# A change to a kernel

A Trainium2 kernel in raw Bass. Each change is traced through the code before it is run; then its result is given, and at the end why.

## The inputs

From the reference program:

~~~python
D_MODEL = 1024
BATCH = 1
SEQ = 2048
DEPTH = 1
D_MIX = 2 * D_MODEL
GROUP_W = D_MIX // 4
HEAD_DIM = 64
N_HEADS_DIFF = GROUP_W // (2 * HEAD_DIM)
DIFF_V_DIM = 2 * HEAD_DIM
N_HEADS_SB = GROUP_W // HEAD_DIM
N_HEADS_FOX = GROUP_W // HEAD_DIM
N_HEADS_MEM = 4
MEM_HEAD_DIM = GROUP_W // N_HEADS_MEM
MEM_LEN = 256
NUM_BUCKETS = 32
MAX_DISTANCE = 128
BLOCK_Q = 128
EPS = 1e-6
NEG = -1e30
COL_SIZES = (GROUP_W, GROUP_W, GROUP_W, GROUP_W, GROUP_W, GROUP_W, GROUP_W, GROUP_W, GROUP_W, N_HEADS_FOX, GROUP_W, D_MIX)
D_IN_PROJ = sum(COL_SIZES)
COL_SPLITS = tuple(int(c) for c in np.cumsum(COL_SIZES)[:-1])
kernel_name = 'hybrid_diff_stickbreak_fox_mem_block'
_drawn_inputs = setup_inputs
def setup_inputs(seed: int = 0) -> dict:
    key = jax.random.key(seed)
    ks = jax.random.split(key, 12)
    f32 = jnp.float32
    x = jax.random.normal(ks[0], (BATCH, SEQ, D_MODEL), f32)
    mem = jax.random.normal(ks[1], (BATCH, MEM_LEN, D_MODEL), f32)
    w_in = jax.random.normal(ks[2], (DEPTH, D_MODEL, D_IN_PROJ), f32) * D_MODEL ** -0.5
    b_forget = jax.random.uniform(ks[3], (DEPTH, N_HEADS_FOX), f32, minval=1.0, maxval=4.0)
    w_mem_kv = jax.random.normal(ks[4], (DEPTH, D_MODEL, 2 * GROUP_W), f32) * D_MODEL ** -0.5
    w_out = jax.random.normal(ks[5], (DEPTH, D_MIX, D_MODEL), f32) * D_MIX ** -0.5
    pre_norm = 1.0 + 0.05 * jax.random.normal(ks[6], (DEPTH, D_MODEL), f32)
    post_norm = 1.0 + 0.05 * jax.random.normal(ks[7], (DEPTH, D_MODEL), f32)
    mem_norm = 1.0 + 0.05 * jax.random.normal(ks[8], (DEPTH, D_MODEL), f32)
    diff_lambda = 0.1 * jax.random.normal(ks[9], (DEPTH, 4, HEAD_DIM), f32)
    diff_head_norm = 1.0 + 0.05 * jax.random.normal(ks[10], (DEPTH, DIFF_V_DIM), f32)
    rel_bias = 0.5 * jax.random.normal(ks[11], (NUM_BUCKETS, N_HEADS_DIFF), f32)
    return {'x': x, 'mem': mem, 'w_in': w_in, 'b_forget': b_forget, 'w_mem_kv': w_mem_kv,
            'w_out': w_out, 'pre_norm': pre_norm, 'post_norm': post_norm, 'mem_norm': mem_norm,
            'diff_lambda': diff_lambda, 'diff_head_norm': diff_head_norm, 'rel_bias': rel_bias}
def setup_inputs(seed=0):
    import zlib
    import numpy as np
    out = dict(_drawn_inputs(seed))
    spreads = {}
    factors = {'mem_norm': 8.0, 'diff_lambda': 4.915, 'b_forget': 2.778, 'diff_head_norm': 8.0}
    for name, (base, spread) in spreads.items():
        noise = np.random.default_rng([zlib.crc32(name.encode()), seed]).standard_normal(out[name].shape)
        drawn = base * np.exp(spread * noise) if base else spread * noise
        out[name] = __import__('jax').numpy.asarray(drawn.astype(out[name].dtype))
    for name, factor in factors.items():
        out[name] = (out[name] * factor).astype(out[name].dtype)
    return out
~~~

## The kernel

This version passes the check below. Parts that the changes do not touch are left out, as marked.

~~~python
from contextlib import ExitStack
import concourse.bass as bass
import numpy as np
from concourse import mybir
ALU = mybir.AluOpType
ACT = mybir.ActivationFunctionType
AX_X = mybir.AxisListType.X
F32 = mybir.dt.float32
F16 = mybir.dt.float16
BF16 = mybir.dt.bfloat16
P = 128
HEAD_DIM = 64
GROUP_W = 512
PAIR_W = 128
UNITS = GROUP_W // PAIR_W
# ... lines 16 to 20 left out
W_SCALE = 64.0
GATE_MIN = -41.0
BANK = 512
# ... lines 24 to 28 left out
S_BANKS, T_BANKS, J_BANKS, PT_RING, ROWS = 3, 2, 2, 4, 4
Q, K, V, G = range(4)
HK, HQ, LQ, LK = range(4)
COL_FORGET = 9 * GROUP_W
HEADS_FOX = GROUP_W // HEAD_DIM
# ... lines 34 to 37 left out
        self.kind, self.group, self.slot, self.scale = kind, group, slot, scale
        base = 3 * GROUP_W * group
        self.col = {Q: base, K: base + GROUP_W, V: base + 2 * GROUP_W, G: COL_GATE + GROUP_W * group}
# ... lines 41 to 43 left out
UNIT = [
# ... lines 45 to 59 left out
class Plan:
# ... lines 61 to 110 left out
    def value_stream(self):
        for g in range(self.n_steps):
# ... lines 113 to 115 left out
            for q in range(len(todo) + MIX_LAG):
                if q < len(todo):
                    if diff and q + 1 < len(todo):
                        yield "combine", g, todo[q + 1]
                    yield "turn", g, todo[q]
                if q >= MIX_LAG:
                    r = q - MIX_LAG
                    yield "mix", g, todo[r], r == 0, r == len(todo) - 1
    def end_stream(self):
        for g in range(self.n_steps):
            yield "take", g
            if UNIT[self.steps[g][0]].kind == "diff":
                yield "variance", g
                yield "root", g
            yield "post", g
            yield "y", g
    def gate_stream(self):
        for g, (t, i) in enumerate(self.steps):
            if i == 0:
                yield "convert", (t, G)
            yield from self.project("g", t, G, g)
            yield "gate", g
# ... lines 138 to 144 stand in the diff
        for t in range(1, len(UNIT)):
            yield "convert", (t, V)
            yield "convert", (t, Q)
            yield "convert", (t, K)
            wide = [("qk", t, kind, c) for c in range(chunks) for kind in (Q, K)]
            early = [("v", t, V, i) for i in range(self.nt)]
            own = EARLY_V[t] * self.nt // 16
            for q, job in enumerate(wide):
                yield from self.project(*job)
                yield "halves", job
                for v in early[q * own // len(wide):(q + 1) * own // len(wide)]:
                    yield from self.project(*v)
                    yield "halves", v
# ... lines 158 to 163 stand in the diff
            yield "part", (what, t, kind, index), k, k + step
    def allowed(self, op):
        what, a = op[0], op[1]
        done = self.done
        if what in ("part", "halves") and (self.open or a) != a:
# ... lines 169 to 177 left out
        if what == "exp":
            return UNIT[self.steps[a][0]].kind != "stick" or ("log", op[2][0]) in done
# ... lines 180 to 191 left out
        if what in ("variance", "post"):
# ... lines 193 to 205 left out
        return next(n for n, r, c, _ in self.chunks[g] if r == m and c == k0 * P)
    def estimate(self, op):
# ... lines 208 to 217 left out
        what, a = op[0], op[1]
        kind = UNIT[self.steps[a][0]].kind if isinstance(a, int) else None
# ... lines 220 to 259 left out
        elif what == "part":
            job, k0, k1 = op[1:]
            each = 0.64 if job[0] == "qk" else 0.17
            unit = self.steps[job[3]][0] if job[0] == "g" else job[1]
# ... lines 264 to 286 left out
    def order(self):
# ... lines 288 to 295 left out
        while heads:
# ... lines 297 to 308 left out
            _, name, op, clock, new = best
# ... lines 310 to 322 left out
    def target(self, t):
        first, last = self.first_chunk[t - 1], self.last_chunk[t - 1]
# ... lines 325 to 328 left out
        what, a = op[0], op[1]
# ... lines 330 to 380 left out
def build(nc, x, mem, w_in, b_forget, w_mem_kv, w_out, pre_norm, post_norm, mem_norm,
          diff_lambda, diff_head_norm, rel_bias, pick, dmask, out):
    _, SEQ, D = x.shape
    KT = D // P
    NT = SEQ // P
    NC = SEQ // BANK
    D_MIX = w_out.shape[1]
    YT = D_MIX // P
    MEM_T = mem.shape[1] // P
    MEM_LEN = mem.shape[1]
    DIST_W = pick.shape[1]
    plan = Plan(SEQ, KT)
    assert D == KT * P and MEM_T == 2 and KT * P <= 1024
    y_dram = nc.dram_tensor("y_halves", (2, D_MIX, SEQ), F16, kind="Internal").ap()
# ... lines 395 to 399 left out
    w_cols = w_in[0].rearrange("(k p) n -> p k n", p=P)
    w_mem_cols = w_mem_kv[0].rearrange("(k p) n -> p k n", p=P)
    w_out_rows = w_out[0].rearrange("(k p) n -> k p n", p=P)
    with ExitStack() as ctx:
        def sb(name, shape, dt):
            return ctx.enter_context(nc.sbuf_tensor(name, shape, dt))
        def sem(name):
            return ctx.enter_context(nc.semaphore(name))
        s_bank = [ctx.enter_context(nc.psum_tensor(f"scores{b}", [P, BANK], F32)) for b in range(S_BANKS)]
        t_bank = [ctx.enter_context(nc.psum_tensor(f"turned{b}", [P, BANK], F32)) for b in range(T_BANKS)]
# ... lines 410 to 412 left out
        hT = big[:, 0:2 * KT * SEQ].rearrange("p (h k s) -> p h k s", h=2, k=KT)
        wo = big[:, 0:2 * YT * D].rearrange("p (h k n) -> p h k n", h=2, k=YT)
        st_len = max(6 * SEQ, 5 * 2 * D)
        stack_flat = sb("stack", [P, st_len], F16)
        stack = stack_flat[:, 0:6 * SEQ].rearrange("p (a s) -> p a s", a=6)
        planes = sb("planes", [P, 4, max(SEQ, KT * MEM_LEN)], F16)
# ... lines 419 to 421 left out
        ws = sb("ws", [P, 2, KT * P], F32)
# ... lines 423 to 450 left out
        gain = sb("gain", [P, 2, KT], F32)
        eps = sb("eps", [P, 1], F32)
        one = sb("one", [P, 1], F32)
        TILES = MEM_T + NT
# ... lines 455 to 457 left out
        tile_banks = [(s_bank[0], s_bank[1]), (t_bank[0], t_bank[1])]
        memT = planes[:, 0:2, 0:KT * MEM_LEN].rearrange("p h (k s) -> p h k s", k=KT)
        HALF = KT // 2
        km_sb = values[1][:, 0:4].rearrange("p a b c -> p (a b c)").rearrange("p (h s) -> p h s", h=2)
        vm_sb = values[0][:, 0:1].rearrange("p a b c -> p (a b) c")
        f_w = turned[:, 0].rearrange("p a b -> p (a b)")[:, 0:2 * KT * HEADS_FOX] \
            .rearrange("p (h k n) -> p h k n", h=2, k=KT)
        f_wf = junk[:, 0:KT * HEADS_FOX]
        pick_sb = stack_flat[0:BUCKETS, 0:2 * DIST_W].bitcast(F32)
        dmask_sb = stack_flat[0:UNITS, 2 * DIST_W:4 * DIST_W].bitcast(F32)
        rel_sb = stack_flat[0:BUCKETS, 4 * DIST_W:4 * DIST_W + 2 * UNITS].bitcast(F32)
        dist_sb = stack_flat[0:UNITS, 4 * DIST_W + 16:6 * DIST_W + 16].bitcast(F32)
        lam_sb = stack_flat[:, 6 * DIST_W + 16:6 * DIST_W + 16 + 8 * HEAD_DIM].bitcast(F32)
        b_sb = sc[0:HEADS_FOX, 15:16]
        fl = [rows[0:HEADS_FOX, r, 0:SEQ] for r in range(4)]
        c_parts = planes[0:HEADS_FOX, 0:3, 0:SEQ].bitcast(BF16)
        tile_in = [sem(f"tile_in{b}") for b in range(3)]
        consts_in, pool_made, consts_made = sem("consts_in"), sem("pool_made"), sem("consts_made")
        root_ready, norm_step, tile_n, tile_t, tile_g, tile_hi, tile_done = (
            sem(n) for n in ("root_ready", "norm_step", "tile_n", "tile_t", "tile_g", "tile_hi", "tile_done"))
        mw_in = [sem(f"mw_in{b}") for b in range(2)]
        mw_hi, mw_ready, mj_full, mj_hi, mj_done = (
            sem(n) for n in ("mw_hi", "mw_ready", "mj_full", "mj_hi", "mj_done"))
        m_stored = [sem(f"m_stored{b}") for b in range(2)]
        f_full, f_step, f_act, lam_step, lam_exp, lam_done, pre_stored, dist_full, dist_ready, near_stored = (
# ... lines 483 to 488 stand in the diff
        def mem_first(s):
            return sum(mem_count(r) for r in range(s))
        def km_view(n):
# ... lines 492 to 494 left out
        def mem_out(n):
            s, t = MEM_JOBS[n]
            if s < UNITS:
                return j_bank[n % 2][:, 0:MEM_LEN], km_view(n)
            return j_bank[n % 2][:, 0:P], vm_view(n)
        def mem_high(act, n):
            act.wait_ge(mj_full, n + 1)
            if n >= 2:
                act.wait_ge(m_stored[n % 2], 16 * (n // 2))
            src, dst = mem_out(n)
            nc.scalar.activation(dst[:, 0], src, ACT.Copy, scale=1.0 / W_SCALE).then_inc(mj_hi, 1)
        def mem_low(dve, n):
            dve.wait_ge(mj_hi, n + 1)
            src, dst = mem_out(n)
            nc.vector.scalar_tensor_tensor(dst[:, 1], src, 1.0 / W_SCALE, dst[:, 0], op0=ALU.mult,
                                           op1=ALU.subtract).then_inc(mj_done, 1)
        def junk_lam(a):
            return y_f[:, a, 0:HEAD_DIM]
        with nc.Block() as block:
            @block.sync
            def _(sp):
                def load_tile(a):
                    src = mem[0, a * P:(a + 1) * P, :] if a < MEM_T else x[0, (a - MEM_T) * P:(a - MEM_T + 1) * P, :]
                    if a >= 3:
                        sp.wait_ge(tile_n, a - 2)
                    sp.dma_start(x_in[a % 3], src).then_inc(tile_in[a % 3], 16)
# ... lines 521 to 524 left out
                sp.dma_start(b_sb, b_forget[0].rearrange("(h a) -> h a", a=1)).then_inc(consts_in, 16)
# ... lines 526 to 528 left out
                sp.dma_start(lam_sb, diff_lambda[0].rearrange("a d -> (a d)").partition_broadcast(P)) \
                    .then_inc(consts_in, 16)
                sp.dma_start(head_gain[:, :], diff_head_norm[0].partition_broadcast(P)).then_inc(consts_in, 16)
                sp.dma_start(f_wf.rearrange("p (k n) -> p k n", k=KT),
# ... lines 533 to 543 stand in the diff
                for h in range(UNITS):
                    sp.dma_start(near_dram[h], bass.AP(dist_dram.tensor, h * DIST_W, [[1, P], [1, 2 * P]])) \
                        .then_inc(pre_stored, 16)
                sp.wait_ge(f_step, F_STEPS)
                for part in range(3):
                    sp.dma_start(c_dram[part], c_parts[:, part, :]).then_inc(pre_stored, 16)
                for b in range(2):
                    sp.wait_ge(m_stored[b], 16 * len(MEM_JOBS) // 2)
                sp.wait_ge(pre_stored, 16 * (3 + UNITS))
            @block.gpsimd
            def _(pool):
# ... lines 555 to 564 left out
                for n, (s, t) in enumerate(MEM_JOBS):
# ... lines 566 to 568 left out
                    else:
                        pool.dma_start(vm_dram[t, s - UNITS], vm_view(n)).then_inc(m_stored[n % 2], 16)
            @block.scalar
            def _(act):
                nc.scalar.preload_act_table_set("natural_log_exp_and_others")
                act.wait_ge(consts_made, 6)
                def root(a):
# ... lines 576 to 581 left out
                    nc.scalar.activation(sc[:, 2 + a % 2:3 + a % 2], sc[:, a % 2:a % 2 + 1], ACT.Ln,
                                         scale=1.0 / D, bias=eps[:, :]).then_inc(norm_step, 1)
                    act.wait_ge(norm_step, 3 * a + 2)
                    nc.scalar.activation(sc[:, 4 + a % 2:5 + a % 2], sc[:, 2 + a % 2:3 + a % 2], ACT.Exp,
                                         scale=-0.5).then_inc(norm_step, 1)
                def high(a):
# ... lines 588 to 590 left out
                    else:
                        dst = hT[:, 0, :, (a - MEM_T) * P:(a - MEM_T + 1) * P]
                    nc.scalar.copy(dst, x_g[a % 2].rearrange("p (k s) -> p k s", k=KT)).then_inc(tile_hi, 1)
                for a in range(TILES):
                    root(a)
                    if a >= 1:
                        high(a - 1)
                high(TILES - 1)
# ... lines 599 to 621 stand in the diff
                nc.vector.memset(one[:, :], 1.0).then_inc(consts_made, 1)
                nc.vector.memset(ones3[:, :], 1.0).then_inc(consts_made, 1)
                dve.wait_ge(pool_made, 6)
                nc.vector.tensor_copy(ident_b[:, :], ident[:, :]).then_inc(consts_made, 1)
# ... lines 626 to 630 left out
                nc.vector.tensor_scalar(f_w[:, 0], f_wf.rearrange("p (k n) -> p k n", k=KT), W_SCALE, None,
                                        ALU.mult).then_inc(consts_made, 1)
                dve.wait_ge(consts_made, 8)
                nc.vector.scalar_tensor_tensor(f_w[:, 1], f_wf.rearrange("p (k n) -> p k n", k=KT), W_SCALE,
                                               f_w[:, 0], op0=ALU.mult, op1=ALU.subtract).then_inc(consts_made, 1)
                for a in range(2):
                    nc.vector.tensor_tensor_reduce(
                        out=junk_lam(a), in0=lam_sb[:, 2 * a * HEAD_DIM:(2 * a + 1) * HEAD_DIM],
                        in1=lam_sb[:, (2 * a + 1) * HEAD_DIM:(2 * a + 2) * HEAD_DIM], scale=1.0, scalar=0.0,
                        op0=ALU.mult, op1=ALU.add, accum_out=sc[:, 10 + a:11 + a]).then_inc(lam_step, 1)
                def norm(a):
                    s0, r0, v, h = (sc[:, c + a % 2:c + a % 2 + 1] for c in (0, 4, 6, 8))
                    dve.wait_ge(norm_step, 3 * a + 3)
                    nc.vector.tensor_scalar(v, s0, 1.0 / D, EPS, ALU.mult, ALU.add).then_inc(root_ready, 1)
# ... lines 645 to 647 left out
                    nc.vector.tensor_scalar(v, v, -0.5, 1.5, ALU.mult, ALU.add).then_inc(root_ready, 1)
# ... lines 649 to 652 left out
                def gained(a):
# ... lines 654 to 660 left out
                    dve.wait_ge(tile_hi, a + 1)
                    if a < MEM_T:
                        dst = memT[:, :, :, a * P:(a + 1) * P]
                    else:
# ... lines 665 to 670 stand in the diff
                        gained(a - 1)
                gained(TILES - 1)
                dve.wait_ge(lam_exp, 1)
                nc.vector.tensor_tensor(sc[:, 14:15], sc[:, 13:14], sc[:, 12:13], ALU.subtract).then_inc(lam_done, 1)
                dve.wait_ge(lam_done, 1)
                nc.vector.tensor_scalar(neg_lam[:, :], sc[:, 14:15], -LAM_INIT, None, ALU.add).then_inc(lam_done, 1)
                dve.wait_ge(dist_full, 1)
# ... lines 678 to 718 stand in the diff
                for a in range(TILES):
                    pe.wait_ge(tile_n, a + 1)
                    if a >= 2:
                        pe.wait_ge(tile_g, 2 * a - 2)
                    for k in range(KT):
                        last = nc.tensor.transpose(
                            tile_banks[a % 2][k // HALF][:, (k % HALF) * P:(k % HALF + 1) * P],
                            x_n[a % 2][:, k * P:(k + 1) * P], ident[:, :])
                    last.then_inc(tile_t, 1)
                pe.wait_ge(consts_in, 16 * 9)
                pe.wait_ge(tile_g, 2 * TILES)
# ... lines 730 to 735 stand in the diff
                        pe.wait_ge(mj_done, n - 1)
                    dst, _ = mem_out(n)
                    w = wt[:, s % 4]
                    for k in range(KT):
                        for a, b in ((0, 0), (0, 1), (1, 0)):
                            if s < UNITS:
                                lhs, rhs = w[:, a, k, :], memT[:, b, k, :]
                            else:
                                lhs, rhs = memT[:, a, k, t * P:(t + 1) * P], w[:, b, k, :]
# ... lines 745 to 760 stand in the diff
            sem(n) for n in ("max_ready", "coef_step", "combined", "probs_ready"))
        t_full, t_hi, t_free, pv_done, o_copied = (
            sem(n) for n in ("t_full", "t_hi", "t_free", "pv_done", "o_copied"))
# ... lines 764 to 769 left out
        stacked = [sem(f"stacked{c}") for c in range(NC)]
# ... lines 771 to 777 left out
        KINDS = [UNIT[t].kind for t, _ in plan.steps]
# ... lines 779 to 798 left out
        def col(g, m):
# ... lines 800 to 804 left out
        def job_out(j):
            n, what, t, kind, index = j
            bank = j_bank[n % J_BANKS]
            if what == "qk":
                scale = (UNIT[t].scale if kind == Q else 1.0) / W_SCALE
                hi, lo = (HQ, LQ) if kind == Q else (HK, LK)
                at = slice(index * BANK, (index + 1) * BANK)
                return bank[:, :], planes[:, hi, at], planes[:, lo, at], scale
            if what == "v":
                v = values[UNIT[t].slot][:, index]
                return bank[:, 0:P], v[:, 0], v[:, 1], 1.0 / W_SCALE
            if what == "g":
                return bank[:, 0:P], None, None, 1.0 / W_SCALE
            at = slice(index % 4 * P, (index % 4 + 1) * P)
            y = y_halves[:, index // 4 % 2]
            return bank[:, 0:P], y[:, 0, at], y[:, 1, at], 1.0
        with nc.Fori(0, UNITS) as it:
            with nc.Block() as block:
                @block.sync
                def _(sp):
                    def load_weights(c):
# ... lines 826 to 833 stand in the diff
                    def load_up_to(n):
                        nonlocal issued
                        while issued < min(n, len(every)):
# ... lines 837 to 839 left out
                    sp.dma_start(values[1][:, 0:MEM_T].rearrange("p a b c -> p a (b c)"),
                                 vm_dram[:, bass.ds(it, 1)].rearrange("t u p h n -> p (u t) (h n)")) \
                        .then_inc(mem_landed, 16)
                    sp.dma_start(KM, km_dram[bass.ds(it, 1)].rearrange("u p h s -> p (u h) s")) \
                        .then_inc(mem_landed, 16)
                    sp.dma_start(near_f[:, :], near_dram[bass.ds(it, 1)].rearrange("a p n -> (a p) n")) \
                        .then_inc(near_landed, 16)
                    for op, *args in plan.script:
                        if op == "convert":
                            load_up_to(args[0][0] + 3)
                        if op == "stacks":
# ... lines 851 to 855 left out
                            if not UNIT[t].has_k:
                                sp.dma_start(stack[:, 0:2, at], planes[:, HQ:LQ + 1, at]).then_inc(stacked[c], 16)
                                continue
                            for h in range(2):
                                src = planes[h * 64:h * 64 + 64, :, at]
                                dst = stack[:, 3 * h:3 * h + 3, at]
                                sp.dma_start(dst[0:64], src[:, 0:3, :]).then_inc(stacked[c], 16)
                                sp.dma_start(dst[64:128], src[:, 3:0:-1, :]).then_inc(stacked[c], 16)
                        if op == "sums":
                            sp.wait_ge(s_free, plan.last_chunk[STICK])
                            sp.dma_start(c_rows, c_dram[:, bass.ds(2 * it, 2), :]).then_inc(c_landed, 16)
                        if op == "store":
# ... lines 868 to 872 left out
                            sp.dma_start(dst[bass.ds(UNIT[t].group * UNITS + it, 1), :, :,
# ... lines 874 to 878 left out
                def _(pe):
# ... lines 880 to 882 left out
                            pe.wait_ge(j_free, n - J_BANKS + 1)
                        return j_bank[n % J_BANKS]
                    def part(j, k0, k1):
# ... lines 886 to 892 stand in the diff
                        if what == "qk":
                            dst = bank[:, :]
                            pairs = [(wt[:, kind, a, k, :], hT[:, b, k, index * BANK:(index + 1) * BANK])
                                     for k in range(k0, k1) for a, b in ((0, 0), (0, 1), (1, 0))]
                        else:
                            i = index if what == "v" else plan.steps[index][1]
                            dst = bank[:, 0:P]
                            pairs = [(hT[:, a, k, i * P:(i + 1) * P], wt[:, kind, b, k, :])
                                     for k in range(k0, k1) for a, b in ((0, 0), (0, 1), (1, 0))]
                        for q, (lhs, rhs) in enumerate(pairs):
                            last = nc.tensor.matmul(dst, lhs, rhs, start=(k0 == 0 and q == 0),
                                                    stop=(k1 == KT and q == len(pairs) - 1))
                        if k1 == KT:
                            last.then_inc(j_full, 1)
                    def scores(g, n, m, c, w):
# ... lines 908 to 941 left out
                        for q, (at, width, lhs, rhs) in enumerate(parts):
                            last = nc.tensor.matmul(bank[:, at:at + width], lhs, rhs, start=(q == 0),
                                                    stop=(q == len(parts) - 1), skip_group_check=True)
                        last.then_inc(s_full, 1)
                    def turn(g, tau, m, k0, tiles):
# ... lines 947 to 952 left out
                        for k in range(tiles):
                            last = nc.tensor.transpose(t_bank[tau % T_BANKS][:, k * P:(k + 1) * P],
                                                       row(g, m)[:, (k0 + k) * P:(k0 + k + 1) * P], ident[:, :])
                        last.then_inc(t_full, 1)
                    def mix(g, tau, m, k0, tiles, first, end):
                        unit = UNIT[plan.steps[g][0]]
# ... lines 959 to 963 left out
                        for k in range(tiles):
                            for q, (a, b) in enumerate(((0, 0), (0, 1), (1, 0))):
                                last = nc.tensor.matmul(
# ... lines 967 to 971 left out
                        last.then_inc(pv_done, 1)
# ... lines 973 to 987 left out
                def _(act):
                    def convert(c):
                        n, t, kind = c
                        act.wait_ge(w_in_sem[n % 2], (n // 2 + 1) * 16)
                        nc.scalar.activation(wt[:, kind, 0],
                                             ws[:, n % 2, :].rearrange("p (k n) -> p k n", k=KT), ACT.Copy,
                                             scale=W_SCALE).then_inc(w_hi, 1)
                    def high(j):
                        n, what, t, kind, index = j
                        src, dst, _, scale = job_out(j)
                        act.wait_ge(j_full, n + 1)
                        if what == "qk" and t:
                            act.wait_ge(stacked[index], STACKED[t - 1])
# ... lines 1001 to 1003 left out
                        nc.scalar.activation(dst, src, ACT.Copy, scale=scale).then_inc(j_hi, 1)
                    def stick_exp(n, w):
# ... lines 1006 to 1008 left out
                        nc.scalar.activation(e, s_bank[n % S_BANKS][:, 0:w], ACT.Abs).then_inc(stick_abs, 1)
                        act.wait_ge(stick_abs, at + 1)
                        nc.scalar.activation(e, e, ACT.Exp, scale=-1.0).then_inc(stick_e, 1)
                    def stick_log(n, w):
                        e = e_buf[n % 3][:, 0:w]
                        act.wait_ge(stick_e, n - plan.first_chunk[STICK] + 1)
                        nc.scalar.activation(e, e, ACT.Ln, bias=one[:, :]).then_inc(stick_ln, 1)
                    for op, *args in plan.script:
# ... lines 1017 to 1051 left out
                        if op == "root":
                            d = DIFF_STEP[g]
                            act.wait_ge(var_ready, d + 1)
                            nc.scalar.activation(sc[:, 3:4], sc[:, 2:3], ACT.Ln).then_inc(var_ln, 1)
# ... lines 1056 to 1058 left out
                        if op == "exp":
                            n, m, c, w = args[1]
                            mine = row(g, m)[:, c:c + w]
                            if KINDS[g] == "stick":
                                act.wait_ge(s_free, n + 1)
                                nc.scalar.activation(mine, mine, ACT.Exp).then_inc(probs_ready, 1)
# ... lines 1065 to 1071 left out
                def _(dve):
                    def low(j):
                        n, what, t, kind, index = j
                        src, hi, lo, scale = job_out(j)
# ... lines 1076 to 1078 left out
                    def convert(c):
                        n, t, kind = c
                        dve.wait_ge(w_hi, n + 1)
                        nc.vector.scalar_tensor_tensor(
                            wt[:, kind, 1], ws[:, n % 2, :].rearrange("p (k n) -> p k n", k=KT), W_SCALE,
                            wt[:, kind, 0], op0=ALU.mult, op1=ALU.subtract).then_inc(w_ready, 1)
                    def stick_chunk(g, n, m, c, w):
# ... lines 1086 to 1095 left out
                        nc.vector.tensor_tensor_scan(out=s[:, ::-1], data0=e[:, ::-1], data1=e[:, ::-1],
                                                     initial=start, op0=ALU.add, op1=ALU.bypass) \
                            .then_inc(stick_sum, 1)
                        dve.wait_ge(stick_sum, at + 1)
                        nc.vector.tensor_tensor(row(g, m)[:, c:c + w], z, s, ALU.subtract).then_inc(s_free, 1)
                    def soft_chunk(g, n, m, c, w):
                        r = (2 * g + m) % ROWS
                        dve.wait_ge(s_full, n + 1)
                        nc.vector.tensor_scalar(row(g, m)[:, c:c + w], s_bank[n % S_BANKS][:, 0:w], 1.0,
                                                -3.0e38, ALU.mult, ALU.max,
                                                accum_out=mx[:, r, c // BANK:c // BANK + 1]).then_inc(s_free, 1)
# ... lines 1107 to 1146 left out
                    def variance(g):
                        at = POST_AT[g]
                        rz0 = rz[:, 0:1]
                        nc.vector.reciprocal(rz0, z_sum[:, col(g, 0)]).then_inc(post_step, 1)
                        dve.wait_ge(o_copied, g + 1)
                        nc.vector.tensor_tensor_reduce(out=junk[:, :], in0=o_copy[:, :], in1=o_copy[:, :],
                                                       scale=1.0, scalar=0.0, op0=ALU.mult, op1=ALU.add,
# ... lines 1154 to 1163 left out
                    def post(g):
# ... lines 1165 to 1173 left out
                        elif kind in ("forget", "mem"):
# ... lines 1175 to 1182 left out
                            for h in range(heads):
                                s = slice(h * wide, (h + 1) * wide)
                                last = nc.vector.scalar_tensor_tensor(y[:, s], o_copy[:, s], rz[:, h:h + 1],
                                                                      gate_s[:, s], op0=ALU.mult, op1=ALU.mult)
                            last.then_inc(post_step, 1)
                        else:
# ... lines 1189 to 1192 left out
                            nc.vector.tensor_scalar(h, h, -0.5, 1.5, ALU.mult, ALU.add).then_inc(post_step, 1)
# ... lines 1194 to 1243 left out
            with nc.Block() as block:
                @block.gpsimd
                def _(pool):
# ... lines 1247 to 1255 left out
        out_banks = [(s_bank[0], s_bank[1]), (t_bank[0], t_bank[1])]
# ... lines 1257 to 1264 left out
        with nc.Block() as block:
            @block.sync
            def _(sp):
                def load_y(q):
                    if q >= 2:
                        sp.wait_ge(out_full, 2 * (q - 1))
                    src = y_dram[:, :, q * 2 * P:(q + 1) * 2 * P].rearrange("h (k f) s -> f h k s", f=P)
                    for h in range(2):
                        sp.dma_start(yl[q % 2][:, h], src[:, h]).then_inc(y_in[q % 2], 16)
# ... lines 1274 to 1282 stand in the diff
                for i in range(NT):
                    if i >= 2:
                        sp.wait_ge(out_ready, i - 1)
# ... lines 1286 to 1290 left out
                    if i % 2 == 0 and i // 2 + 1 >= 2 and i // 2 + 1 < PAIRS:
                        load_y(i // 2 + 1)
                sp.wait_ge(out_ready, NT)
                sp.dma_start(out[0, (NT - 1) * P:NT * P, :], o_out[(NT - 1) % 2]) \
                    .then_inc(out_stored[(NT - 1) % 2], 16)
                for b in range(2):
                    sp.wait_ge(out_stored[b], 16 * (NT // 2))
            @block.tensor
            def _(pe):
                pe.wait_ge(y_in[0], 32)
                for k in range(YT):
                    pe.wait_ge(wo_ready, k + 1)
                    for i in range(2):
                        for n in range(2):
                            for a, b in ((0, 0), (0, 1), (1, 0)):
                                last = nc.tensor.matmul(
# ... lines 1307 to 1309 left out
                        if k == YT - 1:
                            last.then_inc(out_full, 1)
                for i in range(2, NT):
# ... lines 1313 to 1316 left out
                    for n in range(2):
                        for k in range(YT):
                            for a, b in ((0, 0), (0, 1), (1, 0)):
                                last = nc.tensor.matmul(
# ... lines 1321 to 1323 left out
                    last.then_inc(out_full, 1)
            @block.scalar
            def _(act):
                for k in range(YT):
                    act.wait_ge(wo_in[k % 2], 16 * (k // 2 + 1))
                    nc.scalar.activation(wo[:, 0, k], ws[:, k % 2, :], ACT.Copy, scale=W_SCALE).then_inc(wo_hi, 1)
                for i in range(NT):
                    act.wait_ge(out_full, i + 1)
                    for n in range(2):
                        nc.scalar.activation(scrap[n][:, :], out_banks[i % 2][n][:, :], ACT.Square,
                                             scale=1.0 / W_SCALE, accum_out=sc[:, n:n + 1]).then_inc(out_sq, 1)
                    act.wait_ge(out_step, OUT_STEPS * i + 1)
                    nc.scalar.activation(sc[:, 3:4], sc[:, 2:3], ACT.Ln).then_inc(out_root, 1)
                    act.wait_ge(out_root, 2 * i + 1)
                    nc.scalar.activation(sc[:, 4:5], sc[:, 3:4], ACT.Exp, scale=-0.5).then_inc(out_root, 1)
            @block.vector
            def _(dve):
                for k in range(YT):
                    dve.wait_ge(wo_hi, k + 1)
                    nc.vector.scalar_tensor_tensor(wo[:, 1, k], ws[:, k % 2, :], W_SCALE, wo[:, 0, k],
                                                   op0=ALU.mult, op1=ALU.subtract).then_inc(wo_ready, 1)
                dve.wait_ge(gain_in, 16)
                for i in range(NT):
# ... lines 1347 to 1349 left out
                    nc.vector.tensor_tensor(sc[:, 6:7], sc[:, 0:1], sc[:, 1:2], ALU.add).then_inc(var_sum, 1)
                    dve.wait_ge(var_sum, i + 1)
                    nc.vector.tensor_scalar(v, sc[:, 6:7], 1.0 / D, EPS, ALU.mult, ALU.add).then_inc(out_step, 1)
# ... lines 1353 to 1386 left out
~~~

## The check

Each version is built for the chip and then run in the instruction-level simulator with its race detector on. The run must end, and the outputs must be finite and agree with the reference within bounds. A version can fail by a data race, a semaphore race, a deadlock, NaN or inf, wrong values, a read of memory that it has not written, or a refusal by the build. The simulator fills memory that was never written with NaN and refuses most reads of bytes that still belong to an earlier tile. The race detector takes semaphore waits and drains, with what follows from them, as order. Queue order serves between TensorE's matmuls and transposes, except in the row-tile case below; on another engine it does not order a compute instruction's write after an earlier compute instruction's read, whatever the distance. It also counts as data races, when nothing orders them, two engines on one PSUM bank and 32-partition quadrant, reads included; two matmuls from different row tiles of one tiling mode into one bank and quadrant; and two Pool instructions in which different Q7 cores both read or both write the same 16 partitions, the cores being counted from each operand's start partition. A wait on an engine's compute instruction covers its earlier compute instructions. Most reads of SBUF or PSUM bytes last written under another tensor's name are refused, padding included.

## Change 1, to the kernel above

~~~diff
--- before.py
+++ after.py
@@ -138,7 +138,6 @@
             yield "silu", g
     def projection_stream(self):
         chunks = self.nt * P // BANK
-        yield "convert", (0, Q)
         for c in range(chunks):
             yield from self.project("qk", 0, Q, c)
             yield "halves", ("qk", 0, Q, c)
@@ -158,6 +157,7 @@
             for v in early[own:]:
                 yield from self.project(*v)
                 yield "halves", v
+        yield "convert", (0, Q)
     def project(self, what, t, kind, index):
         step = 1 if what == "qk" else self.k_tiles // 2
         for k in range(0, self.k_tiles, step):
@@ -483,6 +483,7 @@
             sem(n) for n in ("f_full", "f_step", "f_act", "lam_step", "lam_exp", "lam_done", "pre_stored",
                              "dist_full", "dist_ready", "near_stored"))
         F_STEPS = NC + 8
+        assert 2 * UNITS % 4 == Q
         MEM_JOBS = [(s, t) for s in range(2 * UNITS) for t in ((0,) if s < UNITS else range(MEM_T))]
         def mem_count(s):
             return 1 if s < UNITS else MEM_T
@@ -533,11 +534,13 @@
                              w_cols[:, :, COL_FORGET:COL_FORGET + HEADS_FOX]).then_inc(consts_in, 16)
                 for a in range(3, TILES):
                     load_tile(a)
-                for s in range(2 * UNITS):
+                for s in range(2 * UNITS + 1):
                     if s >= 2:
                         sp.wait_ge(mw_ready, s - 1)
-                    sp.dma_start(ws[:, s % 2, :].rearrange("p (k n) -> p k n", k=KT),
-                                 w_mem_cols[:, :, s * P:(s + 1) * P]).then_inc(mw_in[s % 2], 16)
+                    src = w_mem_cols[:, :, s * P:(s + 1) * P] if s < 2 * UNITS else \
+                        w_cols[:, :, UNIT[0].col[Q]:UNIT[0].col[Q] + P]
+                    sp.dma_start(ws[:, s % 2, :].rearrange("p (k n) -> p k n", k=KT), src) \
+                        .then_inc(mw_in[s % 2], 16)
                 sp.wait_ge(dist_ready, 1)
                 sp.dma_start(dist_dram, dist_sb).then_inc(near_stored, 16)
                 sp.wait_ge(near_stored, 16)
@@ -599,23 +602,21 @@
                 act.wait_ge(lam_step, 2)
                 nc.scalar.activation(sc[:, 12:14], sc[:, 10:12], ACT.Exp).then_inc(lam_exp, 1)
                 n = 0
-                for s in range(2 * UNITS):
+                for s in range(2 * UNITS + 1):
                     act.wait_ge(mw_in[s % 2], 16 * (s // 2 + 1))
                     if s >= 4:
                         act.wait_ge(mj_full, mem_first(s - 3))
                     nc.scalar.activation(wt[:, s % 4, 0], ws[:, s % 2, :].rearrange("p (k n) -> p k n", k=KT),
                                          ACT.Copy, scale=W_SCALE).then_inc(mw_hi, 1)
+                    if s == 2:
+                        act.wait_ge(f_step, NC + 1)
+                        nc.scalar.activation(fl[1], fl[1], ACT.Exp, scale=-1.0).then_inc(f_act, 1)
+                        act.wait_ge(f_act, 1)
+                        nc.scalar.activation(fl[1], fl[1], ACT.Ln, bias=one[0:HEADS_FOX, :]).then_inc(f_act, 1)
                     if s >= 1:
                         for _ in range(mem_count(s - 1)):
                             mem_high(act, n)
                             n += 1
-                for _ in range(mem_count(2 * UNITS - 1)):
-                    mem_high(act, n)
-                    n += 1
-                act.wait_ge(f_step, NC + 1)
-                nc.scalar.activation(fl[1], fl[1], ACT.Exp, scale=-1.0).then_inc(f_act, 1)
-                act.wait_ge(f_act, 1)
-                nc.scalar.activation(fl[1], fl[1], ACT.Ln, bias=one[0:HEADS_FOX, :]).then_inc(f_act, 1)
             @block.vector
             def _(dve):
                 nc.vector.memset(eps[:, :], EPS).then_inc(consts_made, 1)
@@ -665,6 +666,36 @@
                         dst = hT[:, :, :, (a - MEM_T) * P:(a - MEM_T + 1) * P]
                     nc.vector.tensor_tensor(dst[:, 1], x_g[a % 2].rearrange("p (k s) -> p k s", k=KT), dst[:, 0],
                                             ALU.subtract).then_inc(tile_done, 1)
+                def forget_gates(s):
+                    if s == 1:
+                        for c in range(NC):
+                            dve.wait_ge(f_full, c + 1)
+                            nc.vector.tensor_scalar(fl[0][:, c * BANK:(c + 1) * BANK], s_bank[c % 2][0:HEADS_FOX, :],
+                                                    1.0 / W_SCALE, b_sb, ALU.mult, ALU.add).then_inc(f_step, 1)
+                        dve.wait_ge(f_step, NC)
+                        nc.vector.scalar_tensor_tensor(fl[1], fl[0], -1.0, fl[0], op0=ALU.mult, op1=ALU.max) \
+                            .then_inc(f_step, 1)
+                    if s == 3:
+                        dve.wait_ge(f_act, 2)
+                        nc.vector.scalar_tensor_tensor(fl[1], fl[0], 0.0, fl[1], op0=ALU.min,
+                                                       op1=ALU.subtract).then_inc(f_step, 1)
+                        dve.wait_ge(f_step, NC + 2)
+                        nc.vector.tensor_tensor_scan(out=fl[2], data0=fl[1], data1=fl[1], initial=0.0, op0=ALU.add,
+                                                     op1=ALU.bypass).then_inc(f_step, 1)
+                    if s == 4:
+                        dve.wait_ge(f_step, NC + 3)
+                        nc.vector.tensor_scalar(c_parts[:, 0], fl[2], -1.0, None, ALU.mult).then_inc(f_step, 1)
+                        dve.wait_ge(f_step, NC + 4)
+                        nc.vector.scalar_tensor_tensor(fl[3], fl[2], -1.0, c_parts[:, 0], op0=ALU.mult,
+                                                       op1=ALU.subtract).then_inc(f_step, 1)
+                    if s == 5:
+                        dve.wait_ge(f_step, NC + 5)
+                        nc.vector.tensor_copy(c_parts[:, 1], fl[3]).then_inc(f_step, 1)
+                    if s == 6:
+                        dve.wait_ge(f_step, NC + 6)
+                        nc.vector.tensor_tensor(fl[3], fl[3], c_parts[:, 1], ALU.subtract).then_inc(f_step, 1)
+                        dve.wait_ge(f_step, NC + 7)
+                        nc.vector.tensor_copy(c_parts[:, 2], fl[3]).then_inc(f_step, 1)
                 for a in range(TILES):
                     norm(a)
                     if a >= 1:
@@ -678,41 +709,16 @@
                 nc.vector.tensor_tensor(dist_sb, t_bank[0][0:UNITS, 0:DIST_W], dmask_sb, ALU.add) \
                     .then_inc(dist_ready, 1)
                 n = 0
-                for s in range(2 * UNITS):
+                for s in range(2 * UNITS + 1):
                     dve.wait_ge(mw_hi, s + 1)
                     nc.vector.scalar_tensor_tensor(
                         wt[:, s % 4, 1], ws[:, s % 2, :].rearrange("p (k n) -> p k n", k=KT), W_SCALE,
                         wt[:, s % 4, 0], op0=ALU.mult, op1=ALU.subtract).then_inc(mw_ready, 1)
+                    forget_gates(s)
                     if s >= 1:
                         for _ in range(mem_count(s - 1)):
                             mem_low(dve, n)
                             n += 1
-                for _ in range(mem_count(2 * UNITS - 1)):
-                    mem_low(dve, n)
-                    n += 1
-                for c in range(NC):
-                    dve.wait_ge(f_full, c + 1)
-                    nc.vector.tensor_scalar(fl[0][:, c * BANK:(c + 1) * BANK], s_bank[c % 2][0:HEADS_FOX, :],
-                                            1.0 / W_SCALE, b_sb, ALU.mult, ALU.add).then_inc(f_step, 1)
-                dve.wait_ge(f_step, NC)
-                nc.vector.scalar_tensor_tensor(fl[1], fl[0], -1.0, fl[0], op0=ALU.mult, op1=ALU.max).then_inc(f_step, 1)
-                dve.wait_ge(f_act, 2)
-                nc.vector.scalar_tensor_tensor(fl[1], fl[0], 0.0, fl[1], op0=ALU.min,
-                                               op1=ALU.subtract).then_inc(f_step, 1)
-                dve.wait_ge(f_step, NC + 2)
-                nc.vector.tensor_tensor_scan(out=fl[2], data0=fl[1], data1=fl[1], initial=0.0, op0=ALU.add,
-                                             op1=ALU.bypass).then_inc(f_step, 1)
-                dve.wait_ge(f_step, NC + 3)
-                nc.vector.tensor_scalar(c_parts[:, 0], fl[2], -1.0, None, ALU.mult).then_inc(f_step, 1)
-                dve.wait_ge(f_step, NC + 4)
-                nc.vector.scalar_tensor_tensor(fl[3], fl[2], -1.0, c_parts[:, 0], op0=ALU.mult,
-                                               op1=ALU.subtract).then_inc(f_step, 1)
-                dve.wait_ge(f_step, NC + 5)
-                nc.vector.tensor_copy(c_parts[:, 1], fl[3]).then_inc(f_step, 1)
-                dve.wait_ge(f_step, NC + 6)
-                nc.vector.tensor_tensor(fl[3], fl[3], c_parts[:, 1], ALU.subtract).then_inc(f_step, 1)
-                dve.wait_ge(f_step, NC + 7)
-                nc.vector.tensor_copy(c_parts[:, 2], fl[3]).then_inc(f_step, 1)
             @block.tensor
             def _(pe):
                 pe.wait_ge(pool_made, 6)
@@ -730,6 +736,16 @@
                 nc.tensor.matmul(t_bank[0][0:UNITS, 0:DIST_W], rel_sb, pick_sb, start=True, stop=True) \
                     .then_inc(dist_full, 1)
                 pe.wait_ge(tile_done, TILES)
+                for c in range(NC):
+                    if c >= 2:
+                        pe.wait_ge(f_step, c - 1)
+                    for k in range(KT):
+                        for a, b in ((0, 0), (0, 1), (1, 0)):
+                            last = nc.tensor.matmul(
+                                s_bank[c % 2][0:HEADS_FOX, :], f_w[:, a, k, :],
+                                hT[:, b, k, c * BANK:(c + 1) * BANK], start=(k == 0 and a == b == 0),
+                                stop=(k == KT - 1 and a == 1))
+                    last.then_inc(f_full, 1)
                 for n, (s, t) in enumerate(MEM_JOBS):
                     pe.wait_ge(mw_ready, s + 1)
                     if n >= 2:
@@ -745,16 +761,6 @@
                             last = nc.tensor.matmul(dst, lhs, rhs, start=(k == 0 and a == b == 0),
                                                     stop=(k == KT - 1 and a == 1))
                     last.then_inc(mj_full, 1)
-                for c in range(NC):
-                    if c >= 2:
-                        pe.wait_ge(f_step, c - 1)
-                    for k in range(KT):
-                        for a, b in ((0, 0), (0, 1), (1, 0)):
-                            last = nc.tensor.matmul(
-                                s_bank[c % 2][0:HEADS_FOX, :], f_w[:, a, k, :],
-                                hT[:, b, k, c * BANK:(c + 1) * BANK], start=(k == 0 and a == b == 0),
-                                stop=(k == KT - 1 and a == 1))
-                    last.then_inc(f_full, 1)
         s_full, s_free, stick_e, stick_abs, stick_ln, stick_sp, stick_sum = (
             sem(n) for n in ("s_full", "s_free", "stick_e", "stick_abs", "stick_ln", "stick_sp", "stick_sum"))
         max_ready, coef_step, combined, probs_ready = (
@@ -826,8 +832,9 @@
                         n, t, kind = c
                         if n >= 2:
                             sp.wait_ge(w_ready, n - 1)
+                        ahead = P if (t, kind) == (0, Q) else 0
                         sp.dma_start(ws[:, n % 2, :].rearrange("p (k n) -> p k n", k=KT),
-                                     w_cols[:, :, bass.ds(UNIT[t].col[kind] + it * P, P)]) \
+                                     w_cols[:, :, bass.ds(UNIT[t].col[kind] + ahead + it * P, P)]) \
                             .then_inc(w_in_sem[n % 2], 16)
                     every = [op[1] for op in plan.script if op[0] == "convert"]
                     issued = 0
@@ -886,7 +893,7 @@
                         n, what, t, kind, index = j
                         if k0 == 0:
                             unit = plan.steps[index][0] if what == "g" else t
-                            if index == (unit * NT if what == "g" else 0):
+                            if index == (unit * NT if what == "g" else 0) and (unit, kind) != (0, Q):
                                 pe.wait_ge(w_ready, plan.conv_of[unit, kind] + 1)
                             bank_of(j)
                         bank = j_bank[n % J_BANKS]
@@ -1274,9 +1281,9 @@
                 for k in range(YT):
                     if k >= 2:
                         sp.wait_ge(wo_ready, k - 1)
+                    if k == 0:
+                        load_y(0)
                     sp.dma_start(ws[:, k % 2, :], w_out_rows[k]).then_inc(wo_in[k % 2], 16)
-                    if k == 1:
-                        load_y(0)
                     if k == 9:
                         load_y(1)
                         sp.dma_start(gain_out, post_norm[0].partition_broadcast(P)).then_inc(gain_in, 16)
~~~

### Trace

1. Hunks in the diff's order.
   - `projection_stream`: `convert (0, Q)` moves from the head of the stream to its end, affecting `ws`, `wt[:, 0]`, `w_hi`, `w_ready`.
   - An assert `2 * UNITS % 4 == Q` is added.
   - SP, setup: the weight loop runs 9 trips instead of 8; trip 8 loads the first 128 Q columns of unit 0 into `ws[:, 0]`, `mw_in[0]`.
   - ACT, setup: 9 trips; the `fl[1]` Exp and Ln move from after the loop to s = 2; the tail of `mem_high` folds into trip 8.
   - DVE, setup: `forget_gates(s)` is defined and called at s = 1, 3, 4, 5, 6; it replaces the block after the memory loop. It touches `fl`, `c_parts`, `f_step`, `f_act`, `s_bank[0..1]`.
   - PE, setup: the forget matmuls move before the `MEM_JOBS` loop.
   - Main loop SP: the (0, Q) load reads columns `P` further on.
   - Main loop PE: no `w_ready` wait for (0, Q).
   - Last block SP: `load_y(0)` moves before the first `w_out` load.

2. Does setup trip 8 put the weights in the right slot? `UNITS` = 4, so 8 % 4 = 0 = `Q` and the assert holds. The `ws` slot is 0; SP waits `mw_ready` >= 7, so trip 6 has been converted. ACT waits `mw_in[0]` >= 16 * 5 = 80, and loads 0, 2, 4, 6, 8 give 80. For `wt[:, 0]`, last read by s = 4, ACT waits `mj_full` >= `mem_first(5)` = 4 + 2 = 6, which covers jobs 0..5, that is s = 0..4. The slot is free when written.

3. Do the job counts in the loops still close? Trips 1..4 give one memory job each (s - 1 = 0..3), and trips 5..8 give two each (s - 1 = 4..7): 12 in all, equal to `len(MEM_JOBS)` = 4 + 8. The removed tails are covered by trip 8.

4. Can the moved gates deadlock? PE now computes 4 forget chunks (`NC` = 4) after `tile_done`; chunk 2 waits `f_step` >= 1 and chunk 3 waits `f_step` >= 2. DVE supplies those at s = 1, which needs `mw_hi` >= 2 and `f_full` >= 2, and PE raises `f_full` for chunks 0 and 1 without a wait for `f_step`. ACT gives `mw_hi` = 2 at s = 1 before `mem_high(0)`. DVE reaches `f_step` = 5 before its own `mem_low(0)`. PE then starts job 0, ACT finishes `mem_high(0)`, and at s = 2 ACT raises `mw_hi` to 3 and waits `f_step` >= 5, already coming. `f_act` reaches 2; DVE at s = 3 takes it. No cycle appears.

5. Are the forget banks free? They are `s_bank[0]` and `s_bank[1]`, formerly transposed tiles; PE waits `tile_g` >= 2 * `TILES` before this point. The memory jobs use `j_bank`. DVE's read of `s_bank[c % 2]` is followed by the `f_step` increment PE awaits for c = 2, 3. The weights `f_w` were finished before the tile loop on DVE, which `tile_done` covers.

6. Which bytes does the moved chain write? `fl` lies in `rows[0:8]`. The output is `c_parts = planes[0:HEADS_FOX, 0:3, 0:SEQ].bitcast(BF16)`: partitions 0..7, planes 0, 1 and 2, columns 0..2047. Who else holds `planes` at this point? `memT = planes[:, 0:2, 0:KT * MEM_LEN]`, with 8 * 256 = 2048 columns: planes 0 and 1, all 128 partitions. So `c_parts[:, 0]` is exactly `memT[0:8, 0]`, the high half of the transposed memory, and `c_parts[:, 1]` is the low half on those partitions.

7. When was that safe? In the old order PE issued the forget matmuls after every memory job, and DVE waited `f_full` before any gate work. That wait implied that all reads of `memT` had ended. The diff removes that order: `f_full` now comes before all 12 jobs.

8. Does anything else order the s = 4 write after the reads? DVE at s = 4 has waited `mw_hi` >= 5 and incremented `mw_ready` to 5, then runs `nc.vector.tensor_scalar(c_parts[:, 0], fl[2], -1.0, ...)`. Its latest `mem_low` was n = 2 (trip 3), through `mj_hi` >= 3, so jobs 0..2 are known to be finished. `mw_hi` = 5 needs only `mj_full` >= 3, from ACT's `mem_high(2)` before it; its own wait at s = 4 is for `mj_full` >= `mem_first(1)` = 1. `f_act`, `f_step` and `f_full` say nothing later. Job 3 (s = 3) and jobs 4 and 5 (s = 4) are not covered.

9. Does PE wait for the write instead? Jobs 4 and 5 read `lhs, rhs = memT[:, a, k, t * P:(t + 1) * P], w[:, b, k, :]` after `mw_ready` >= 5, an increment attached to the DVE conversion before the `c_parts` write. Their other wait is `mj_done` >= n - 1, that is 3 for n = 4 and 4 for n = 5. `mj_done` = 3 comes from trip 3 and precedes the write; job 3 waits only for `mw_ready` >= 4 and `mj_done` >= 2. Thus PE reads of `memT` partitions 0..7 in jobs 3 and 4 are unordered with the DVE write. The Trainium skill's overview states that engines run in parallel and synchronise only through semaphores, and names unsynced access to one memory as a real hazard.

10. What about later jobs? Jobs 6..11 wait `mw_ready` >= 6 or more, after the s = 4 write. They would read bf16 forget sums as fp16 memory activations on 8 of 128 contraction partitions in the first k blocks and all others, so V of the memory group would also be wrong. The s = 5 write of `c_parts[:, 1]` damages the low half similarly. The values are damaged as well as raced.

11. Remaining places. In the main loop, trip `it` = 3 loads columns from `col + 512`, inside `w_in`; the result is unused. The last `convert` follows the `halves` of every projection in its stream, and `high` waits `j_full`, so `wt[:, 0]` is no longer read by then. PE's dropped wait for (0, Q) relies on the setup block or the previous iteration having ended. The parity of `ws` and the slot numbering come from unprinted lines. `load_y(0)` writes `yl`, whose definition is left out.

12. Weighing: slots, counts and cycles close, while the `c_parts` writes land in live `memT`. The race between DVE at s = 4 and the PE reads of jobs 3 and 4 is present in the wait structure on every schedule, and it comes before any output comparison. Wrong values would follow behind it. The forecast is a data race in `planes`.

Verdict before the run: it fails with a data race (chance of passing: 3 in 100).

### Result

The version failed with a data race.

~~~text
RaceCondition: Single-core race (core 0)
WRITE(planes) without proper synchronization with prior op READ(planes) which is PE instruction #316, but this WRITE is only synchronized with PE instructions through #313.
Prior Instruction I-1111 :  PE Matmult out=[dt.float32@job1_set:[[512, 128], [1, 256]]] in=[dt.float16@planes_set:[[8192, 128], [1, 256]], dt.float16@wt_set+7168:[[8192, 128], [1, 128]]] start_tensor_calc=False stop_tensor_calc=False tile_size=(128, 128) tile_position=(0, 0) 
Current Instruction I-713 : DVE TensorScalarPtr wait:S[f_step]>=7 out=[dt.bfloat16@planes_set:[[8192, 8], [1, 2048]]] in=[dt.float32@rows_set+4096:[[8192, 8], [1, 2048]], -1] op0=AluOpType.mult reverse0=False op1=AluOpType.bypass reverse1=False apply_transpose=False is_tensor_scalar_addr=False is_scalar_tensor_tensor=False is_tensor_tensor_scan=False negate_second_output=False  update:S[f_step]++1
~~~

## Trying a fix

Steps 6 to 9 found this. `f_step` >= 7 marks the `c_parts[:, 0]` write at s = 4; `job1_set` with 256 columns and `wt_set+7168` (slot 3, `a` = 1) is job 3, a `memT` read. `c_parts` needs bytes dead by then: `fl[0]` and `fl[1]`.

~~~diff
--- before.py
+++ after.py
@@ -471,5 +471,6 @@
         b_sb = sc[0:HEADS_FOX, 15:16]
         fl = [rows[0:HEADS_FOX, r, 0:SEQ] for r in range(4)]
-        c_parts = planes[0:HEADS_FOX, 0:3, 0:SEQ].bitcast(BF16)
+        c_parts = rows[0:HEADS_FOX, 0:2, 0:SEQ].rearrange("p a s -> p (a s)").bitcast(BF16) \
+            .rearrange("p (a s) -> p a s", a=4)
         tile_in = [sem(f"tile_in{b}") for b in range(3)]
         consts_in, pool_made, consts_made = sem("consts_in"), sem("pool_made"), sem("consts_made")
~~~

The three parts now fill `fl[0]` and half of `fl[1]`, leaving `memT` intact. `fl[0]` is last read by the op that brings `f_step` to NC + 2, `fl[1]` by the scan at NC + 3, and every part is written after a wait for at least NC + 3. The SP stores still wait for `F_STEPS`. New risks are the narrowing bitcast of merged rows and another fault behind this one in the main loop; both look smaller than the cure. Chance of passing: 77 in 100.

The patched version passed the check.

The patched version passed, which confirms the new place of `c_parts` and the rearranged bitcast in the simulator; it was not run on a chip. The patch cures the fault: no gate step writes `memT` any more, while the gate chain keeps its place among the memory jobs. It gives up only the values of `fl[0]` and half of `fl[1]`, which nothing reads after the scan. The definition of `rows` is among the lines left out. The race message shows it as float32 with 8192 elements per partition and `fl[2]` at element 4096, which agrees with the sizes used in the patch.

## Why change 1 failed

The Trainium skill's overview gives the rule: engines run in parallel and only semaphores order them. Before the change the gate block followed all 12 `mem_low` calls, and PE raised `f_full` only after every memory job, so the reads of `memT` were covered. A chip would be harmed: jobs 5 to 11 are ordered after the s = 4 write and read the overwritten partitions whatever the timing (values not run).

The trace in hindsight. The forecast before the first run was right. Step 6, which found that `c_parts` and `memT` share bytes, and steps 8 and 9, which count DVE's cover to jobs 0..2 and name job 3, decided it, and they hold. The wrong values of step 10 follow from the same overlap, and the patched version lacks it because `c_parts` no longer touches `planes`. The pass also settles, for the simulator, the doubts of step 11 that rested on left-out lines: the `ws` parity, `yl` under the moved `load_y(0)`, and the dropped `w_ready` wait.

To carry over. When a block of work is moved earlier, list every view that shares bytes with its outputs and check that each reader's last use of the old bytes is still ordered before the write in the new place, directly or through a chain of waits. Check too that the inputs of the block are ready there. Here the order of the old code, and not a dedicated semaphore, kept `memT` alive until its jobs had ended.
